# A change to a kernel

A Trainium2 kernel in Tile. Each change is traced through the code before it is run; then its result is given, and at the end why.

## The inputs

From the reference program:

~~~python
D_MODEL = 1024
BATCH = 1
SEQ = 512
DEPTH = 2
GRID_W = 64
CTX_LEN = 256
N_EVEN = (DEPTH + 1) // 2
N_ODD = DEPTH // 2
HEAD_DIM = 64
ATT_HEADS = D_MODEL // (2 * HEAD_DIM)
KV_HEADS = ATT_HEADS // 4
Q_DIM = ATT_HEADS * HEAD_DIM
KV_DIM = KV_HEADS * HEAD_DIM
ATT_COLS = Q_DIM + 2 * KV_DIM
WINDOW = 128
BLOCK = 128
SPAN = BLOCK + 2 * WINDOW
AXIS_DIM = HEAD_DIM // 2
ROPE_BASE = 10000.0
RWKV_N = 64
RWKV_HEADS = D_MODEL // (2 * RWKV_N)
RWKV_DIM = RWKV_HEADS * RWKV_N
DECAY_LORA = 64
ICLR_LORA = 64
GATE_LORA = 128
RWKV_COLS = 3 * RWKV_DIM + DECAY_LORA + ICLR_LORA + GATE_LORA
RWKV_SPLITS = [RWKV_DIM, 2 * RWKV_DIM, 3 * RWKV_DIM,
               3 * RWKV_DIM + DECAY_LORA, 3 * RWKV_DIM + DECAY_LORA + ICLR_LORA]
IN_COLS = ATT_COLS + RWKV_COLS
FOURIER_GROUPS = 4
D_FF = 4 * D_MODEL
N_MOD = 6
NORM_EPS = 1e-6
GN_EPS = 64e-5
NEG_INF = -1e30
kernel_name = "hybrid_swa_rwkv7_fnet_dit"
_drawn_inputs = setup_inputs
def setup_inputs(seed: int = 0) -> dict:
    key = jax.random.key(seed)
    ks = iter(jax.random.split(key, 40))
    nrm = lambda shape, s: jax.random.normal(next(ks), shape, jnp.float32) * s
    uni = lambda shape: jax.random.uniform(next(ks), shape, jnp.float32, 0.0, 0.6)
    D = D_MODEL
    return {
        "x": nrm((BATCH, SEQ, D), 1.0),
        "c": nrm((BATCH, D), 1.0),
        "ctx": nrm((BATCH, CTX_LEN, D), 1.0),
        "c_ctx": nrm((D,), 1.0),
        "ada_w": nrm((DEPTH, D, N_MOD * D), 0.5 * D ** -0.5),
        "ada_b": nrm((DEPTH, N_MOD * D), 0.01),
        "norm1_g": 1.0 + nrm((DEPTH, D), 0.02),
        "norm2_g": 1.0 + nrm((DEPTH, D), 0.02),
        "mix_w_in": nrm((N_EVEN, D, IN_COLS), D ** -0.5),
        "mix_w_out": nrm((N_EVEN, Q_DIM + RWKV_DIM, D), (Q_DIM + RWKV_DIM) ** -0.5),
        "attn_sink": nrm((N_EVEN, ATT_HEADS), 0.5),
        "shift_mu_prev": uni((N_EVEN, RWKV_COLS)),
        "shift_mu_next": uni((N_EVEN, RWKV_COLS)),
        "decay_w0": nrm((N_EVEN, 2, RWKV_DIM), 0.5),
        "decay_w2": nrm((N_EVEN, 2, DECAY_LORA, RWKV_DIM), 0.1),
        "iclr_a0": nrm((N_EVEN, 2, RWKV_DIM), 0.5),
        "iclr_a2": nrm((N_EVEN, 2, ICLR_LORA, RWKV_DIM), 0.1),
        "gate_g2": nrm((N_EVEN, GATE_LORA, RWKV_DIM), GATE_LORA ** -0.5),
        "key_kk": 0.85 + nrm((N_EVEN, RWKV_DIM), 0.05),
        "key_ka": 1.0 + nrm((N_EVEN, RWKV_DIM), 0.05),
        "bonus_rk": nrm((N_EVEN, RWKV_HEADS, RWKV_N), 0.1),
        "lnx_g": 1.0 + nrm((N_EVEN, RWKV_DIM), 0.02),
        "lnx_b": nrm((N_EVEN, RWKV_DIM), 0.01),
        "fourier_w_out": nrm((N_ODD, D, D), D ** -0.5),
        "mlp_w1": nrm((DEPTH, D, D_FF), D ** -0.5),
        "mlp_w2": nrm((DEPTH, D_FF, D), D_FF ** -0.5),
        "final_g": 1.0 + nrm((D,), 0.02),
    }
def setup_inputs(seed=0):
    import zlib
    import numpy as np
    out = dict(_drawn_inputs(seed))
    spreads = {}
    factors = {'ctx': 3.378,
     'norm1_g': 8.0,
     'norm2_g': 18.454,
     'attn_sink': 8.0,
     'decay_w2': 4.517,
     'key_kk': 200.0,
     'key_ka': 55.536,
     'lnx_g': 200.0,
     'lnx_b': 200.0,
     'final_g': 21.271,
     'decay_w0': 7.11,
     'iclr_a0': 6.245,
     'fourier_w_out': 4.443}
    for name, (base, spread) in spreads.items():
        noise = np.random.default_rng([zlib.crc32(name.encode()), seed]).standard_normal(out[name].shape)
        drawn = base * np.exp(spread * noise) if base else spread * noise
        out[name] = __import__('jax').numpy.asarray(drawn.astype(out[name].dtype))
    for name, factor in factors.items():
        out[name] = (out[name] * factor).astype(out[name].dtype)
    return out
~~~

## The kernel

This version passes the check below. Parts that the changes do not touch are left out, as marked.

~~~python
import numpy as np
import concourse.bass as bass
import concourse.tile as tile
from concourse import mybir
F32 = mybir.dt.float32
F32R = mybir.dt.float32r
AF = mybir.ActivationFunctionType
ALU = mybir.AluOpType
AX = mybir.AxisListType
PSUM = bass.MemoryType.PSUM
DRAM = bass.MemoryType.DRAM
D, T, C = 1024, 512, 256
SGB, STB = 10, 5
TC = T + C
# ... lines 15 to 81 left out
    for pp in range(128):
# ... lines 83 to 103 left out
def host(inp):
# ... lines 105 to 128 left out
    put("a0", col(f["iclr_a0"][0].reshape(-1)))
    put("kkk", col(f["key_kk"][0]))
    put("kka", col(f["key_ka"][0]))
    put("rk", col(f["bonus_rk"][0].reshape(-1)))
# ... lines 133 to 135 left out
    put("cc", np.concatenate([col(f["c"][0]), col(f["c_ctx"])], 1))
# ... lines 137 to 141 left out
    a0, a1 = f["ada_w"][0], f["ada_w"][1]
    r["adaA"] = np.stack([a0[:, o : o + 512].reshape(4, 2, 128, 512).transpose(0, 2, 1, 3).reshape(4, 128, 1024) for o in (0, 1024)])
    colT = lambda w, o: w[:, o : o + 128].T
    r["adaM"] = np.concatenate([a0[:, o : o + 256].reshape(2, 4, 128, 256).transpose(0, 2, 1, 3).reshape(2, 128, 1024) for o in (512, 1536)])
    r["adaT"] = np.stack([colT(a0, o + 128 * i) for i in range(2) for o in (768, 1792)])
    r["crow"] = np.concatenate([f["c"][0], f["c_ctx"]])[None]
    r["adaB"] = np.stack([colT(a0, 2048 + 128 * i) for i in range(32)] + [colT(a1, 128 * i) for i in range(48)])
    win = f["mix_w_in"][0]
    tiles = [win[:, rw + o : rw + o + 128] for o in order]
# ... lines 151 to 154 left out
    rows = [np.concatenate([wo[64 * j : 64 * j + 64], wo[256 + 64 * j : 320 + 64 * j]]) for j in range(4)]
    wo2 = np.concatenate(rows + [wo[512:]])
# ... lines 157 to 171 left out
def body(tc, I, out, dbg=None):
    nc = tc.nc
    from contextlib import ExitStack
    es = ExitStack()
    act, dve, pool, pe = nc.scalar, nc.vector, nc.gpsimd, nc.tensor
    const = es.enter_context(tc.tile_pool(name="const", bufs=1))
# ... lines 178 to 186 stand in the diff
    cst = const.tile([128, NC1], F32, name="cst")
    nc.scalar.dma_start(cst, I["cst"][:, :NC1])
    def K(name):
        a, b = _CST[name]
        return cst[:, a:b]
    ident = K("ident")
    ones1 = K("ones")
    identr = const.tile([128, 128], F32R, name="identr")
    act.copy(identr, ident)
    mSr = const.tile([128, 384], F32R, name="mSr")
    ngt = wp.tile([128, 384], F32, tag="st", bufs=STB, name="ngt")
    nc.scalar.dma_start(ngt, I["cst"][:, _CST["mS"][0] : _CST["mS"][1]])
# ... lines 199 to 208 left out
    dve.tensor_scalar(hb, vec[:, _VEC["w0"][0] : _VEC["a0"][1]], 0.5, None, ALU.mult)
# ... lines 210 to 218 left out
    act.activation(sg_, V(vec, "cc"), AF.Tanh, scale=0.5)
    dve.tensor_scalar(sg_, sg_, 0.5, 0.5, ALU.mult, ALU.add)
    for w in range(2):
        dve.tensor_tensor(sT[:, :, w], sg_[:, 8 * w : 8 * w + 8], V(vec, "cc", 8 * w, 8), ALU.mult)
    sB = const.tile([128, 1024], F32, name="sB")
    dmae = [nc.sync, nc.scalar]
    def hq(name):
        return h2("op", F32R, name=name)
    def loadh(ap):
        st = wp.tile([128, 512], F32, tag="st", bufs=STB, name="st")
        nc.sync.dma_start(st, ap)
        return st
    def split_w(parts, op=False):
        r = []
        for st in parts:
# ... lines 234 to 242 left out
    def load(ap):
        return [loadh(ap[:, 512 * o : 512 * o + 512]) for o in range(2)]
    def mm3(o, w, k, x, first, last):
        sl = slice(128 * (k % 4), 128 * (k % 4) + 128)
        whi, wlo = w[k // 4][0][:, sl], w[k // 4][1][:, sl]
        pe.matmul(o, whi, x[0], start=first, stop=False)
        pe.matmul(o, whi, x[1], start=False, stop=False)
        pe.matmul(o, wlo, x[0], start=False, stop=last)
    NI = {}
    def after(key):
        return tc.issue_after(NI[key].ins) if key else ExitStack()
    def norm_rows(pool_, xs, n, tag, pg="E", pt="E", eng=None, bcast=True):
        if isinstance(xs, dict):
            acc = [xs.pop("a"), xs.pop("q")]
        else:
            acc = None
            for k in range(8):
                sq = h2(pt, shape=(128, n), name="sq")
                act.activation(sq, xs[k], AF.Square)
                if acc is None:
                    acc = sq
                else:
                    a2 = h2(pt, shape=(128, n), name="sqa")
# ... lines 266 to 270 left out
        for i in range(nt):
            for j, a in enumerate(acc):
                NI["p1"] = pe.matmul(p1[:, i : i + 1], a[:, 128 * i : 128 * i + 128], ones1, start=j == 0, stop=j == len(acc) - 1)
# ... lines 274 to 276 left out
        pool.tensor_tensor(rs[:, :nt], ms[:, :nt], pw.to_broadcast([128, nt]), ALU.pow)
# ... lines 278 to 280 left out
        for i in range(nt):
            NI["p2"] = pe.matmul(p2[:, 128 * i : 128 * i + 128], rs[:, i : i + 1].to_broadcast([128, 128]), ident, start=True, stop=True)
        rb = h2(pg, shape=(128, n), name="rb")
        act.copy(rb, p2[:, :n])
        return rb
    def mod_split(pool_, x, rb, a, b, hi, lo, n, pg="E"):
        t = h2(pg, shape=(128, n), name="ht")
        dve.scalar_tensor_tensor(t, x, a, rb, ALU.mult, ALU.mult)
# ... lines 289 to 299 stand in the diff
    def ada_bg(upto):
        while ada_state["i"] < upto:
# ... lines 302 to 308 stand in the diff
                    act.activation(st, st, AF.Identity, accum_out=ad2[:, i, u : u + 1])
                else:
                    dve.tensor_tensor_reduce(st, st, su, 1.0, col if u else V(vec, "adb", i), ALU.mult, ALU.add, col)
            ada_state["i"] += 1
            if i == NPA - 1:
                pool.tensor_tensor(adv[:, :NPA], ad2[:, :, 0], ad2[:, :, 1], ALU.add)
                pool.tensor_tensor(adv[:, :NPA], adv[:, :NPA], V(vec, "adb", 0, NPA), ALU.add)
    p1 = ExitStack()
    H = es.enter_context(tc.tile_pool(name="H", bufs=1, reuse_waits="tile"))
    HB = {"E": 8, "op": 24, "sg": SGB, "ed": 4}
    def h2(tag, dt=F32, shape=(128, 512), name="h2"):
        return H.tile(list(shape), dt, tag=tag, bufs=HB[tag], name=name)
    wpn = [0]
    def wpg(dt=F32, shape=(128, 512), name="wpg"):
        wpn[0] += 1
        return wp.tile(list(shape), dt, tag=("whi", "wlo")[wpn[0] % 2], bufs=3, name=name)
    def sub(t, base, dims):
        a = t[:]
        return bass.AP(tensor=a.tensor, offset=a.offset + base, ap=[a.ap[0]] + dims)
    es0 = ExitStack()
    P0 = es0.enter_context(tc.tile_pool(name="P0", bufs=1, reuse_waits="tile"))
    GRP = 3
    st0, xs, cs_, wg = [], [], [], []
    for g in range(2):
        for i in range(4):
            for k in range(2):
                st = h2("op", name="st0")
                nc.sync.dma_start(st, I["adaA"][g, i][:, 512 * k : 512 * k + 512])
                st0.append(st)
        if g == 0:
            for k in range(8):
                t = h2("sg", name=f"x{k}")
                nc.sync.dma_start(t, I["xT"][k])
                xs.append(t)
    mark("ada0")
    bc = lambda c, n: c.unsqueeze(2).to_broadcast([128, n, 2])
    def arow(w, n, pt, pa, mats):
        for k in range(8):
            pe.matmul(pa[0:2, 0 : 128 * n], sT[:, k, :], mats[k], start=(k == 0), stop=(k == 7))
        row = h2("op", shape=(2, 128 * n), name="row")
        act.copy(row, pa[0:2, 0 : 128 * n])
        for u in range(n):
            pe.transpose(pt[:, w, u, :], row[:, 128 * u : 128 * u + 128], ident[0:2, 0:2])
    def aab(pt, j, n):
        js = slice(j, j + n)
# ... lines 354 to 356 left out
    pt = pst("iv", (128, 2, 4, 2))
    arow(0, 4, pt, pst("ch"), st0[0:8])
    rbx = norm_rows(P0, xs, T, "rk", "op")
    arow(1, 4, pt, pst("ch"), st0[8:16])
    aab(pt, 0, 4)
    for m in range(GRP):
        w = []
        for st in load(I["win"][m]):
            hi = P0.tile([128, 512], F32R, tag="gh", bufs=2 * GRP, name="gh")
            lo = P0.tile([128, 512], F32R, tag="gl", bufs=2 * GRP, name="gl")
# ... lines 367 to 370 left out
    for k in range(8):
        t = P0.tile([128, C], F32, name=f"c{k}")
        nc.sync.dma_start(t, I["cT"][k])
        cs_.append(t)
    adaT = []
    sC = P0.tile([128, 1024], F32, name="sC")
# ... lines 377 to 387 stand in the diff
    hx, hc = [], []
    gl_ = [pst("mm") for m in range(GRP)]
    gc_ = [pst(t) for t in ("rk", "ch", "ch")]
    def gctx(m):
        return gc_[m][:, :C]
    def lat(j):
        hi, lo = h2("op", F32R, name="hhi"), h2("op", F32R, name="hlo")
        mod_split(P0, xs[j], rbx, AB0[:, j, 2:3], AB0[:, j, 0:1], hi, lo, T, "op")
        hx.append((hi, lo))
        for m in range(GRP):
            mm3(gl_[m], wg[m], j, hx[j], j == 0, j == 7)
    hct = []
    def con(j):
        if j % 2 == 0:
            hct.append((h2("E", F32R, (128, 2, C), "hchi"), h2("E", F32R, (128, 2, C), "hclo")))
# ... lines 403 to 405 left out
        act.activation(h, h, AF.Identity, scale=AB0[:, j, 3:4], bias=AB0[:, j, 1:2])
# ... lines 407 to 409 left out
        for m in range(GRP):
            mm3(gctx(m), wg[m], j, hc[j], j == 0, j == 7)
    sums = P0.tile([128, 4, 4], F32, name="sums")
    def asum(i, w, eng):
        o = sums[:, i // 2, 2 * (i % 2) + w : 2 * (i % 2) + w + 1]
        if eng is dve:
            jd = P0.tile([128, 1024], F32, tag="jd", bufs=1, name="jd")
            dve.tensor_tensor_reduce(jd, adaT[4 + i], (sB, sC)[w], 1.0, 0.0, ALU.mult, ALU.add, o)
        else:
            jk = P0.tile([128, 1024], F32, tag="jk", bufs=2, name="jk")
            pool.tensor_tensor(jk, adaT[4 + i], (sB, sC)[w], ALU.mult)
            act.activation(jk, jk, AF.Identity, accum_out=o)
# ... lines 422 to 426 left out
    for j in range(4):
        lat(j)
    pt = pst("iv", (128, 2, 2, 2))
    for w in range(2):
        arow(w, 2, pt, pst("rk"), [adaT[2 * w + k // 4][:, 256 * (k % 4) : 256 * (k % 4) + 256] for k in range(8)])
    aab(pt, 4, 2)
    rbc = norm_rows(P0, cs_, C, "rk", "op", eng=pool)
    for j in range(4):
        con(j)
    for j in (4, 5):
        lat(j)
# ... lines 438 to 445 left out
    for j in (6, 7):
        lat(j)
# ... lines 448 to 453 left out
    P = p1.enter_context(tc.tile_pool(name="P", bufs=1, reuse_waits="tile"))
    def z3(name="z3", dt=F32, shape=(128, TC)):
        return P.tile(list(shape), dt, tag="z3", bufs=5, name=name)
    def p4(shape, name="p4", dt=F32):
        return P.tile(list(shape), dt, tag="p4", bufs=2, name=name)
    def cpg(name, shape=(128, 512)):
        return P.tile(list(shape), F32, tag="cp", bufs=7, name=name)
    def inproj(m, ctx=True):
        if m < GRP:
            return gl_[m], gctx(m)
        mark(f'proj{m}')
# ... lines 465 to 471 stand in the diff
            for k in range(8):
                mm3(pc[:, :C], w, k, hc[k], k == 0, k == 7)
        return pl, pc
    def shifted(m, z, pl, pc=None):
# ... lines 476 to 482 stand in the diff
    SPL = {}
    def spill(kind, hp, z, w0=0):
        if kind not in SPL:
            SPL[kind] = dr.tile([6, 128, 4, 128], F32, name=f"spl_{kind}")
        nc.sync.dma_start(SPL[kind][w0:, :, hp, :].rearrange("w p t -> p w t"), z.rearrange("p (w t) -> p w t", t=128))
    def page(kind, w, alloc):
        t = alloc(shape=(128, 4, 128), name="pg" + kind)
        nc.sync.dma_start(t, SPL[kind][w])
        return t
    def key(hp, pl, pc):
        mark(f"key{hp}")
        k = shifted(1 + hp, z3("k"), pl, pc)
        spill("k", hp, k)
        kr = z3("kr")
        act.activation(kr, k, AF.Copy, scale=V(vec, "kkk", hp))
        sq = z3("sq")
        act.activation(sq, kr, AF.Square)
        pn = pst("iv")
        for i in range(6):
            pe.matmul(pn[:, 2 * i : 2 * i + 2], sq[:, 128 * i : 128 * i + 128], K("hind"), start=True, stop=True)
        ns = P.tile([128, 12], F32, tag="ns", bufs=2, name="ns")
        dve.tensor_scalar(ns, pn[:, 0:12], 1e-12, None, ALU.add)
# ... lines 505 to 511 stand in the diff
                    pe.matmul(pb[64 * hh : 64 * hh + 64, 128 * i : 128 * i + 128], nr[:, q + hh : q + hh + 1].to_broadcast([128, 64]), ident, start=True, stop=True)
            dve.tensor_tensor(kr[:, off : off + n], kr[:, off : off + n], pb[:, :n], ALU.mult)
        spill("kk", hp, kr)
    X1 = [h2("sg", F32R, (128, 2, C), "X1c"), h2("sg", F32R, name="X1l0"), h2("sg", F32R, name="X1l1")]
    X2 = [h2("sg", F32R, (128, C), "X2c"), h2("sg", F32R, name="X2l")]
    x1 = lambda a, lat: X1[1 + a][:] if lat else X1[0][:, a, :]
    def lowrank(pl, pc):
        mark("lowrank")
        zl = shifted(0, z3("zl"), pl, pc)
        act.activation(zl[0:64, :], zl[0:64, :], AF.Tanh)
        for lat, o, n in ((0, 0, C), (1, C, T)):
            z = zl[:, o : o + n]
            act.copy(x1(0, lat)[0:64], z[0:64])
            act.copy(x1(0, lat)[64:128], z[0:64])
            act.copy(x1(1, lat)[64:128], z[64:128])
            act.copy(x1(1, lat)[0:64], z[64:128])
            dve.tensor_tensor(X2[lat][0:64], z[0:64], x1(0, lat)[0:64], ALU.subtract)
            dve.tensor_tensor(X2[lat][64:128], z[64:128], x1(1, lat)[64:128], ALU.subtract)
    def lora(hp):
        mark(f"lora{hp}")
        L_ = h2("sg", F32R, (128, 2, 256), f"LW{hp}")
        st = wp.tile([128, 2, 256], F32, tag="st", bufs=STB, name="lwst")
        nc.sync.dma_start(st, I["lw"][hp])
        hi = wp.tile([128, 2, 256], F32R, tag="whi", bufs=3, name="lwhi")
        act.copy(hi, st)
        for a, (h_, l_) in enumerate(((0, 64), (64, 0))):
            act.copy(L_[h_ : h_ + 64, a, :], st[h_ : h_ + 64, a, :])
            dve.tensor_tensor(L_[l_ : l_ + 64, a, :], st[l_ : l_ + 64, a, :], hi[l_ : l_ + 64, a, :], ALU.subtract)
        for a in range(2):
            r = slice(0, 64) if a == 0 else slice(64, 128)
            for d in range(2):
# ... lines 543 to 551 stand in the diff
                spill(f"th{a}{d}", hp, th)
    HW = ((0, 1), (1, 0), (2, 5), (3, 4), (4, 3), (5, 2))
    def c64(t):
        return t.rearrange("p h (c t) -> p (h c) t", t=64)
    class Ops:
        pass
    def sgp(**kw):
        return h2("sg", **kw)
    def prep(i):
        mark(f"prep{i}")
        o = Ops()
        o.GQ, o.PR, o.wc = [[], []], [[], []], []
        lat = i >= 2
        for d in range(2):
            w = HW[i][d]
            th, kk = page(f"th0{d}", w, sgp), page("kk", w, sgp)
            L = sgp(shape=(128, 4, 128), name="L")
            r = page("r", w, sgp) if lat else None
            ta, k = page(f"th1{d}", w, sgp), page("k", w, sgp)
# ... lines 571 to 576 left out
            act.activation(W, L, AF.Exp, scale=-KAPPA)
            iW = L
            act.activation(iW, L, AF.Exp, scale=KAPPA)
            wc = P.tile([128, 4, 2], F32, tag="wc", bufs=6, name="wc")
# ... lines 581 to 583 left out
            for c in range(2):
                cs = slice(64 * c, 64 * c + 64)
                if lat:
                    p_ = h2("op", shape=(128, 4, 128), name="pr")
                else:
                    if c == 0:
                        p2 = h2("ed", shape=(128, 2, 4, 64), name="pr")
# ... lines 591 to 598 left out
                if lat:
                    pool.tensor_tensor(p_[:, :, 64:128], r[:, :, cs], W3, ALU.mult)
                o.PR[d].append(p_)
# ... lines 602 to 607 left out
            for c in range(2):
                cs = slice(64 * c, 64 * c + 64)
                gq = h2("op", shape=(128, 4, 128), name="gq")
# ... lines 611 to 613 left out
        o.wcs = P.tile([128, 2, 2, 4], F32, tag="wcs", bufs=3, name="wcs")
        for d in range(2):
            src = o.wc[d].rearrange("p h c -> p c h")
            pool.tensor_copy(o.wcs[:, :, d, :], src if d == 0 else src[:, ::-1, :])
        return o
    def chunkmats(i, o):
        mark(f"EB{i}")
        lat = i >= 2
        wd = 128 if lat else 64
        o.AB = [P.tile([128, 2, 4, 2, 64], F32, tag="ab", bufs=6, name="ab") for d in range(2)]
        o.ED, o.NAT = [{}, {}], [{}, {}]
        for j in range(2):
            for d in range(2):
                c = j if d == 0 else 1 - j
                if lat:
                    ed = h2("sg", shape=(128, 4, 2, 64), name="ed")
                for hh in range(2):
                    rows = slice(64 * hh, 64 * hh + 64)
                    p = pst("rk", (128, 4, 128))
                    for hp in range(4):
                        pe.matmul(p[:, hp, :wd], o.GQ[d][c][rows, hp, :], o.PR[d][c][rows, hp, :wd], start=True, stop=True)
                    mk = K("mAB")[:, 64 * d : 64 * d + 64].unsqueeze(1).to_broadcast([128, 4, 64])
                    dve.tensor_tensor(o.AB[d][:, c, :, hh, :], p[:, :, 0:64], mk, ALU.mult)
                    if lat:
                        mk = K("mED")[:, 64 * d : 64 * d + 64].unsqueeze(1).to_broadcast([128, 4, 64])
                        dve.tensor_tensor(ed[:, :, hh, :], p[:, :, 64:128], mk, ALU.mult)
                if lat:
                    nc.sync.dma_start(edd[i - 2, d, c], ed)
    edd = dr.tile([4, 2, 2, 128, 4, 2, 64], F32, name="edd")
    def load_ed(i, o):
        for j in range(2):
            for d in range(2):
                c = j if d == 0 else 1 - j
                o.ED[d][c] = h2("ed", shape=(128, 4, 2, 64), name="edl")
                nc.sync.dma_start(o.ED[d][c], edd[i - 2, d, c])
    def naturals(i, o):
        mark(f"nat{i}")
        for j in range(2):
            for d in range(2):
# ... lines 653 to 656 left out
                for hp in range(4):
                    act.activation(gq[:, hp, :], gq[:, hp, :], AF.Copy, scale=o.wc[d][:, hp, c : c + 1])
                nat = gq.rearrange("p h t -> p (h t)")
                p = pst("rk")
                for hp in range(4):
# ... lines 662 to 675 stand in the diff
            qo = 64 if d == 0 else 0
            for b in range(2):
                nc.sync.dma_start(Dg[d, b].rearrange("p (i t) -> i p t", t=32), ABf[d][qo + 32 * b : qo + 32 * b + 32, :, 32 * b : 32 * b + 32])
            Df = Dg[d].rearrange("b p e -> (b p) e")
            for u in range(2):
                if d:
                    nc.sync.dma_start(Mt[rows(u, d), :], Df)
                else:
                    nc.sync.dma_start(M[rows(u, d), :], Df[:, 0:512])
            if d == 0:
                nc.sync.dma_start(Mt[rows(1, 0), 0:496], Df[:, 528:1024])
        def part(t, r, o, dims):
            a = t[r, o : o + 1]
            return bass.AP(tensor=a.tensor, offset=a.offset, ap=[a.ap[0]] + dims)
        by_row, by_col = [[32, 16], [1, 16]], [[1, 16], [32, 16]]
        for u in range(2):
            r = rows(u, 1)
            act.copy(part(M, r, 0, by_row), part(Mt, r, 528 * u, by_col))
# ... lines 694 to 706 stand in the diff
                    dve.tensor_tensor(sub(tt, m * m * m * w, [[m * m, m], [m, m], [1, m]]), sub(a[0], a[1] + s * w, [[32, m], [0, m], [1, m]]),
                                      sub(b[0], b[1] + sb_ * w, [[0, m], [1, m], [rb_, m]]), ALU.mult)
                out_ = sub(pp, 0, [[m * m, n], [m, m], [1, m]]) if step == 0 else sub(R, m, [[s, n], [32, m], [1, m]])
# ... lines 710 to 729 stand in the diff
        act.copy(R3[0:64, 0:16, 24:32], oh[64:128])
        RT = tt
        act.copy(RT[0:64].rearrange("p (i t) -> p i t", t=32), R[0:64].rearrange("p (i t) -> p t i", t=32))
        D2 = dr.tile([2, 2, 16, 32, 32], F32, tag="D2", bufs=2, name="D2")
        D3 = dr.tile([2, 16, 32, 32], F32, tag="D3", bufs=2, name="D3")
        nc.sync.dma_start(D2[0].rearrange("b p i t -> (b p) (i t)"), R[0:32, :])
        nc.sync.dma_start(D3[1].rearrange("p i t -> p (i t)"), R[48:64, :])
        nc.sync.dma_start(D2[1].rearrange("b p i t -> (b p) (i t)"), RT[32:64, :])
        nc.sync.dma_start(D3[0].rearrange("p i t -> p (i t)"), RT[0:16, :])
        Xs = Fm = P.tile([128, 16, 32], F32, tag="Xs", bufs=1, name="Xs")
# ... lines 740 to 745 left out
        p = pst("iv", (128, 16, 32))
# ... lines 747 to 750 left out
        dve.tensor_copy(Fm[0:32], p[0:32])
        p = pst("iv", (128, 16, 32))
        for s in range(16):
            pe.matmul(p[64:96, s, :], Fm[96:128, s, :], ABf[0][96:128, s, 32:64], start=True, stop=True)
            pe.matmul(p[32:64, s, :], Fm[0:32, s, :], ABf[1][0:32, s, 0:32], start=True, stop=True)
# ... lines 756 to 789 stand in the diff
        pu = pst("ch", (128, 4, 2, 64))
        for hp in range(4):
            for hh in range(2):
                for d in range(2):
                    pe.matmul(pu[Qr[d], hp, hh, :], o.AB[d][Qr[d], cc[d], hp, hh, :], zs[Qr[d], hp, hh, :], start=True, stop=True)
        puf = pu.rearrange("p a b t -> p (a b t)")
        act.activation(vu[0][Qr[0], :], puf[Qr[0], :], AF.Copy, scale=-1.0)
        dve.tensor_scalar(vu[1][Qr[1], :], puf[Qr[1], :], -1.0, None, ALU.mult)
        Sn = None
        if not last:
            Sn = Sbd[SS["i"] % 2]
            SS["i"] += 1
            psn = pst("ch", (128, 2, 4, 64))
            for hp in range(4):
                for d in range(2):
                    for hh in range(2):
# ... lines 806 to 829 stand in the diff
            for d in range(2):
                w = HW[i][d]
                if w not in y:
                    y[w] = h2("E", shape=(128, 4, 128), name="y")
                ysl = y[w][:, :, 64 * cc[d] : 64 * cc[d] + 64]
                if i >= 4:
                    dve.tensor_tensor(ysl, ysl, py[:, d], ALU.add)
# ... lines 837 to 845 stand in the diff
    def stp(shape=(128, 512), name="st"):
        return wp.tile(list(shape), F32, tag="st", bufs=STB, name=name)
    csn = []
    def rope(zq, writes):
        p = pst("mm")
        pe.matmul(p, K("perm"), zq, start=True, stop=True)
        t = z3("rt", shape=(128, T))
# ... lines 853 to 858 left out
    def rope_tables():
        csn.extend((stp(name="cos"), stp(name="sin")))
        nc.sync.dma_start(csn[0], I["cst"][:, _CST["cos"][0] : _CST["cos"][1]])
        nc.sync.dma_start(csn[1], I["cst"][:, _CST["sin"][0] : _CST["sin"][1]])
    def attk(pl, pc):
        mark("attk")
        kz, kc, kl = h2("sg", name="kz"), h2("sg", shape=(128, C), name="kc"), h2("sg", name="kl")
        act.copy(kz, pl)
        act.copy(kc, pc[:, :C])
        rope(kz, [(kl, slice(0, T))])
        kfz.append(((kc, 0, C), (kl, C, T)))
    def attv(pl, pc):
        mark("attv")
        vc, vl = h2("sg", shape=(128, C), name="vc"), h2("sg", name="vl")
        act.copy(vc, pc[:, :C])
        act.copy(vl, pl)
        for kv in range(2):
            a, b = (0, 64) if kv == 0 else (64, 0)
            kst, k2 = z3("kst", F32R), z3("k2", F32R)
            for kf, o, n in kfz[0]:
                sl = slice(o, o + n)
# ... lines 880 to 887 left out
        vn = z3("Vn", shape=(128, 6, 128))
        for g in range(2):
            p = pst("mm", (128, 4, 128))
            n = 4 if g == 0 else 2
            for u in range(n):
                q = 4 * g + u
                vz = vc[:, 128 * q : 128 * q + 128] if q < 2 else vl[:, 128 * q - C : 128 * q - C + 128]
                pe.transpose(p[:, u, :], vz, ident)
            act.copy(vn[:, 4 * g : 4 * g + n, :], p[:, :n, :])
        Vn.append(vn)
    qd = dr.tile([4, 128, 4, 128], F32, name="qd")
# ... lines 899 to 909 left out
        act.activation(zg, zg, AF.Tanh, scale=0.5)
# ... lines 911 to 914 left out
    at = {}
# ... lines 916 to 948 left out
                scr = wp.tile([128, 512], F32, tag="st", bufs=STB, name="scr")
# ... lines 950 to 957 left out
        act.activation(esk, esk, AF.Exp, scale=0.125)
# ... lines 959 to 969 left out
        at[b] = (Qst, Q2, esk)
    def attn2(b):
# ... lines 972 to 1004 left out
        pb = pst("mm")
# ... lines 1006 to 1018 left out
        for hp in range(4):
            dve.scalar_tensor_tensor(r[:, hp, :], r[:, hp, :], V(vec, "rk", hp), k[:, hp, :], ALU.mult, ALU.mult)
# ... lines 1021 to 1029 left out
    def outhalf(m, half, ins):
        w = split_w([loadh(I["wout"][m][:, 512 * half : 512 * half + 512])])
        p = pst("mm")
        for k in range(4):
            mm3(p, w, k, ins[k], k == 0, k == 3)
# ... lines 1035 to 1037 left out
    def outA(ms):
# ... lines 1039 to 1041 left out
        for m in ms:
            xo = h2("sg", name="xo")
            nc.sync.dma_start(xo, I["xT"][m])
# ... lines 1045 to 1049 left out
    def read(w):
        mark("read")
        if not rws:
            rws.extend((hq("rwhi"), hq("rwlo")) for hp in range(4))
            g2.append(cpg("g2"))
            nc.sync.dma_start(g2[0], I["g2"])
        zg = cpg("zg", (128, 128))
        nc.sync.dma_start(zg, zgd[w - 2])
        bon = cpg("bon", (128, 4, 128))
        nc.sync.dma_start(bon, bond[w - 2])
        pcn = pst("rk", (128, 4, 128))
# ... lines 1061 to 1063 left out
        y2 = cpg("y2", (128, 4, 128))
        act.activation(y2, pcn, AF.Square)
        pvv = pst("ch")
        for hp in range(4):
            pe.matmul(pvv[:, 2 * hp : 2 * hp + 2], y2[:, hp, :], K("hind"), start=True, stop=True)
        vs = P.tile([128, 8], F32, tag="vs", bufs=2, name="vs")
        dve.tensor_scalar(vs, pvv[:, 0:8], 1.0 / 64, 64e-5, ALU.mult, ALU.add)
        vr = P.tile([128, 8], F32, tag="vr", bufs=2, name="vr")
        pool.tensor_tensor(vr, vs, pw.to_broadcast([128, 8]), ALU.pow)
        pbv = pst("rk", (128, 4, 128))
        for hp in range(4):
            for hh in range(2):
                pe.matmul(pbv[64 * hh : 64 * hh + 64, hp, :], vr[:, 2 * hp + hh : 2 * hp + hh + 1].to_broadcast([128, 64]), ident, start=True, stop=True)
        p = pst("ch", (128, 4, 128))
        for hp in range(4):
            pe.matmul(p[:, hp, :], g2[0][:, 128 * hp : 128 * hp + 128], zg, start=True, stop=True)
        for hp in range(4):
            dve.scalar_tensor_tensor(yc[:, hp, :], yc[:, hp, :], V(vec, "lng", hp), pbv[:, hp, :], ALU.mult, ALU.mult)
            dve.scalar_tensor_tensor(yc[:, hp, :], yc[:, hp, :], V(vec, "lnb", hp), bon[:, hp, :], ALU.add, ALU.add)
        dve.tensor_tensor(yc, yc, p, ALU.mult)
        sl = slice(128 * (w - 2), 128 * (w - 1))
        for hp in range(4):
# ... lines 1086 to 1096 stand in the diff
    O = {}
    PC, PI, PS = 0, 0, 0
    def pri(n):
        return tc.high_priority(offset=n) if n else ExitStack()
    def stage(i):
        with pri(PS):
            O[i] = prep(i)
            chunkmats(i, O[i])
            naturals(i, O[i])
    def invert(i):
        with pri(PI):
            inverse(i, O[i])
# ... lines 1109 to 1120 stand in the diff
        while late:
            late.pop(0)()
    def qtile(j):
        tile_(16 + j, lambda pl, pc: qproj(j, pl), ctx=False)
    fill = {
# ... lines 1126 to 1132 left out
    late.append(lambda: stage(1))
    rope_tables()
    late.append(lambda: invert(1))
    for j in range(4):
        qtile(j)
    tile_(13, lambda pl, pc: gproj(pl), ctx=False)
    tile_(14, attk)
    tile_(15, attv)
    flush()
# ... lines 1142 to 1153 stand in the diff
        for f in fill[i]:
            f()
        del O[i]
        ada_bg(14 + 2 * i)
    for w in (2, 5):
        read(w)
    ada_bg(24)
# ... lines 1161 to 1166 stand in the diff
    SQ = {}
    SQP = []
    def squares(x, k):
        sq = SQP[0].tile([128, 512], F32, tag="sqa" if k == 0 else "sq", bufs=1 if k == 0 else 2, name="sq") if SQP else h2("E", name="sq")
        act.activation(sq, x, AF.Square)
# ... lines 1172 to 1177 left out
    def scaled(x, ai, k):
        a = AM[:, ai, k : k + 1]
        hi, lo = hq("uhi"), hq("ulo")
        act.activation(hi, x, AF.Copy, scale=a)
# ... lines 1182 to 1195 left out
    def xt(name):
        return h2("sg", name=name)
    def zq(name, dt=F32R, shape=(128, 512)):
        return Q.tile(list(shape), dt, tag="zq", bufs=34, name=name)
    def tq(name, shape=(128, 512)):
        return h2("E", shape=shape, name=name)
# ... lines 1202 to 1208 left out
    def mlp(l, xs, ai, sh, gt, nxt):
# ... lines 1210 to 1212 left out
        rb = norm_rows(Q, SQ, T, "rk")
        gs = []
        for f in range(NG):
            st = load(I["w1"][l, f])
            pr = [tq("wb") for u in range(2)]
            for u in range(2):
                b = adv[:, sh + 4 * u : sh + 4 * u + 4].unsqueeze(2).to_broadcast([128, 4, 128])
# ... lines 1220 to 1228 left out
            pb = pst("rk")
# ... lines 1230 to 1239 left out
        for half in range(2):
            zs = []
# ... lines 1242 to 1311 left out
        st = load(I["fw"][m])
# ... lines 1313 to 1318 left out
        for st in fou["w", m]:
# ... lines 1320 to 1333 left out
    AB = {}
    for gp in range(2):
        for t in range(4):
            p = pst(("mm", "mm", "mm", "ch", "ch", "iv", "mm", "mm")[4 * gp + t], (128, 2, 256))
            with after("p1" if 4 * gp + t >= IB else None):
                for gi in range(2):
                    g = 2 * gp + gi
                    for k in range(2):
                        hi, lo = hs[2 * g + k]
                        sl = slice(128 * t, 128 * t + 128)
                        ch, cl = cshi[:, 256 * k : 256 * k + 256], cslo[:, 256 * k : 256 * k + 256]
# ... lines 1345 to 1361 left out
    for g in range(4):
        pp = pst("mm"), pst("mm")
# ... lines 1364 to 1396 left out
        fst = wp.tile([4, 512], F32, tag="st", bufs=STB, name="fst")
# ... lines 1398 to 1402 left out
    for m in range(8):
# ... lines 1404 to 1407 left out
        pq, pp = pst("mm"), pst("mm")
# ... lines 1409 to 1434 left out
        act.activation(y, x, AF.Copy, scale=V(vec, "fg", m))
# ... lines 1436 to 1481 left out
def kernel(**inputs):
# ... lines 1483 to 1486 left out
    I = {k: nc.dram_tensor(k + "_in", a.shape, F32, kind="ExternalInput").ap() for k, a in arrays.items()}
# ... lines 1488 to 1493 left out
~~~

## The check

Each version is built for the chip and then run in the instruction-level simulator with its race detector on. The run must end, and the outputs must be finite and agree with the reference within bounds. A version can fail by a data race, a semaphore race, a deadlock, NaN or inf, wrong values, a read of memory that it has not written, or a refusal by the build. The simulator fills memory that was never written with NaN and refuses most reads of bytes that still belong to an earlier tile. Tile gives a tile its slot at its first write; tiles of one tag take their slots in the order in which the code first writes them, while other ready work may be reordered; a deadlock over slots is found when the kernel is built. The race detector takes semaphore waits and drains, with what follows from them, as order. Queue order serves between TensorE's matmuls and transposes, except in the row-tile case below; on another engine it does not order a compute instruction's write after an earlier compute instruction's read, whatever the distance. It also counts as data races, when nothing orders them, two engines on one PSUM bank and 32-partition quadrant, reads included; two matmuls from different row tiles of one tiling mode into one bank and quadrant; and two Pool instructions in which different Q7 cores both read or both write the same 16 partitions, the cores being counted from each operand's start partition. A wait on an engine's compute instruction covers its earlier compute instructions. Most reads of SBUF or PSUM bytes last written under another tensor's name are refused, padding included.

## Change 1, to the kernel above

~~~diff
--- before.py
+++ after.py
@@ -178,9 +178,15 @@
     wp = es.enter_context(tc.tile_pool(name="wp", bufs=1))
     ps = es.enter_context(tc.tile_pool(name="ps", bufs=1, space=PSUM))
     dr = es.enter_context(tc.tile_pool(name="dr", bufs=1, space=DRAM))
+    WARM = {}
+    PH = [""]
     PSB = {"mm": 3, "rk": 2, "ch": 2, "iv": 1}
     def pst(tag, shape=(128, 512), name="ps"):
-        return ps.tile(list(shape), F32, tag=tag, bufs=PSB[tag], name=name)
+        p = ps.tile(list(shape), F32, tag=tag, bufs=PSB[tag], name=name)
+        for _ in range(WARM.get((PH[0], tag), 0)):
+            a = p[:]
+            pe.matmul(bass.AP(tensor=a.tensor, offset=a.offset, ap=[a.ap[0], [1, 512]]), identr, identr.unsqueeze(1).to_broadcast([128, 4, 128]), start=True, stop=True)
+        return p
     vec = const.tile([128, NV], F32, name="vec")
     nc.sync.dma_start(vec, I["vec"])
     NC1 = _CST["cos"][0]
@@ -289,11 +295,20 @@
         act.activation(hi, t, AF.Identity, bias=b)
         dve.scalar_tensor_tensor(lo, t, b, hi, ALU.add, ALU.subtract)
     def mark(name):
+        PH[0] = name.rstrip("0123456789") if not name.startswith("attn") else name
         if dbg is not None and "_marks" in dbg:
             dbg["_marks"].append((int(nc.get_next_instruction_name().split("-")[1]), name))
     def dump(name, ap):
         if dbg and name in dbg:
             nc.sync.dma_start(dbg[name], ap)
+    def silu_row(t, w, tmp):
+        nc.sync.dma_start(t, I["crow"][:, 1024 * w : 1024 * w + 1024].to_broadcast([128, 1024]))
+        n = 1024 // len(tmp)
+        for u, sr in enumerate(tmp):
+            tu = t[:, n * u : n * u + n]
+            act.activation(sr, tu, AF.Tanh, scale=0.5)
+            dve.tensor_scalar(sr, sr, 0.5, 0.5, ALU.mult, ALU.add)
+            dve.tensor_tensor(tu, sr, tu, ALU.mult)
     ada_state = {"i": 0}
     NPA = 24
     ad2 = const.tile([128, NPA, 2], F32, name="ad2")
@@ -302,7 +317,11 @@
             i = ada_state["i"]
             col = adv[:, i : i + 1]
             for u in range(2):
-                st = loadh(I["adaB"][i][:, 512 * u : 512 * u + 512])
+                if i < NPA:
+                    st = cpg("ada")
+                    nc.sync.dma_start(st, I["adaB"][i][:, 512 * u : 512 * u + 512])
+                else:
+                    st = loadh(I["adaB"][i][:, 512 * u : 512 * u + 512])
                 su = sB[:, 512 * u : 512 * u + 512]
                 if i < NPA:
                     pool.tensor_tensor(st, st, su, ALU.mult)
@@ -377,11 +396,7 @@
     for i in range(8):
         if i == 4:
             for w, t in ((0, sB), (1, sC)):
-                nc.sync.dma_start(t, I["crow"][:, 1024 * w : 1024 * w + 1024].to_broadcast([128, 1024]))
-                sr = P0.tile([128, 1024], F32, tag="jk", bufs=2, name="sr")
-                act.activation(sr, t, AF.Tanh, scale=0.5)
-                dve.tensor_scalar(sr, sr, 0.5, 0.5, ALU.mult, ALU.add)
-                dve.tensor_tensor(t, sr, t, ALU.mult)
+                silu_row(t, w, [P0.tile([128, 1024], F32, tag="jk", bufs=2, name="sr")])
         st = P0.tile([128, 1024], F32, tag="st0", bufs=6, name="st0")
         nc.sync.dma_start(st, I["adaM"][i] if i < 4 else I["adaT"][i - 4])
         adaT.append(st)
@@ -465,7 +480,8 @@
         w = split_w(load(I["win"][m]))
         pl = pst("mm")
         for k in range(8):
-            mm3(pl, w, k, hx[k], k == 0, k == 7)
+            with after(("lora", m - LT, k) if ("lora", m - LT, k) in NI else None):
+                mm3(pl, w, k, hx[k], k == 0, k == 7)
         pc = None
         if ctx:
             pc = pst("ch" if m < 14 else "mm")
@@ -476,7 +492,7 @@
         ctx = pc is not None
         mp, mn, mc = V(vec, "mup", m), V(vec, "mun", m), mcf[:, m : m + 1]
         for p, off, n in (((pc, 0, C),) if ctx else ()) + ((pl, C if ctx else 0, T),):
-            act.activation(z[:, off : off + n], p[:, :n], AF.Identity, scale=mc)
+            NI["sh"] = act.activation(z[:, off : off + n], p[:, :n], AF.Identity, scale=mc)
             dve.scalar_tensor_tensor(z[:, off + 1 : off + n], p[:, : n - 1], mp, z[:, off + 1 : off + n], ALU.mult, ALU.add)
             dve.scalar_tensor_tensor(z[:, off : off + n - 1], p[:, 1:n], mn, z[:, off : off + n - 1], ALU.mult, ALU.add)
         return z
@@ -505,7 +521,7 @@
         nr = P.tile([128, 12], F32, tag="nr", bufs=2, name="nr")
         pool.tensor_tensor(nr, ns, pw.to_broadcast([128, 12]), ALU.pow)
         for off, n in ((0, C), (C, T)):
-            pb = pst("rk")
+            pb = pst(KPB)
             for i in range(n // 128):
                 q = (off // 128 + i) * 2
                 for hh in range(2):
@@ -543,9 +559,9 @@
                 cols = slice(128 * d, 128 * d + 128)
                 th = p4((128, TC), "th")
                 for lat, o, n in ((0, 0, C), (1, C, T)):
-                    p = pst("ch")
+                    p = pst("rk")
                     pe.matmul(p[:, :n], L_[:, a, cols], x1(a, lat), start=True, stop=False)
-                    pe.matmul(p[:, :n], L_[r, a, cols], X2[lat][r], start=False, stop=True)
+                    NI["lora", hp, 4 * a + 2 * d + lat] = pe.matmul(p[:, :n], L_[r, a, cols], X2[lat][r], start=False, stop=True)
                     act.activation(th[:, o : o + n], p[:, :n], AF.Tanh, scale=0.5, bias=hb[:, 8 * a + 4 * d + hp : 8 * a + 4 * d + hp + 1])
                 if a == 0:
                     dve.tensor_scalar(th, th, 0.5, 0.5, ALU.mult, ALU.add)
@@ -662,14 +678,19 @@
                     pe.transpose(p[:, 128 * hp : 128 * hp + 128], gq[:, hp, :], ident)
                 act.copy(nat, p)
                 o.NAT[d][c] = nat
+    I2 = ()
     Rt = P.tile([128, 1024], F32, name="Rt")
     pool.memset(Rt, 0.0)
     pool.memset(sub(Rt, 0, [[33, 32]]), 1.0)
     def inverse(i, o):
         mark(f"inv{i}")
         ABf = [o.AB[d].rearrange("p c h e t -> p (c h e) t") for d in range(2)]
-        Mp, tt = p4((128, 1024), "Minv"), p4((128, 1024), "Mt")
-        M, Mt = Mp[:, 0:512], tt
+        if i in I2:
+            M, Mb, tt = h2("E", name="Minv"), h2("E", name="Mb"), sB
+        else:
+            Mp, tt = p4((128, 1024), "Minv"), p4((128, 1024), "Mt")
+            M, Mb = Mp[:, 0:512], Mp[:, 512:1024]
+        Mt = tt
         Dg = dr.tile([2, 2, 16, 1024], F32, tag="Dg", bufs=2, name="Dg")
         rows = lambda u, d: slice(64 * u + 32 * d, 64 * u + 32 * d + 32)
         for d in (1, 0):
@@ -694,13 +715,13 @@
             act.copy(part(M, r, 16, by_row), part(Mt, r, 512, by_col))
         act.copy(part(M, rows(1, 0), 0, by_row), part(Mt, rows(1, 0), 0, by_row))
         R = Rt
-        dve.tensor_scalar(sub(R, 1, [[66, 8]]), sub(Mp, 1, [[66, 8]]), -1.0, None, ALU.mult)
+        dve.tensor_scalar(sub(R, 1, [[66, 8]]), sub(M, 1, [[66, 8]]), -1.0, None, ALU.mult)
         pp = P.tile([128, 128], F32, tag="pp", bufs=1, name="pp")
         for m in (2, 4, 8):
             n, s = 8 // m, 66 * m
             for step in range(2):
                 if step == 0:
-                    a, b, sb_, rb_ = (Mp, m), (R, 33 * m), s, 32
+                    a, b, sb_, rb_ = (M, m), (R, 33 * m), s, 32
                 else:
                     a, b, sb_, rb_ = (R, 0), (pp, 0), m * m, m
                 for w in range(n):
@@ -710,20 +731,20 @@
                 dve.tensor_reduce(out_, sub(tt, 0, [[m * m * m, n], [m * m, m], [m, m], [1, m]]), AX.X, ALU.add, negate=step == 0)
         lo_, up = slice(0, 64), slice(64, 128)
         Rl = R[:, 0:512].rearrange("p (i t) -> p i t", t=32)
-        Yh = Mp[:, 768:896].rearrange("p (i t) -> p i t", t=8)
-        Yb = Mp[:, 512:768].rearrange("p (i t) -> p i t", t=16)
-        oh = Mp[:, 896:1024].rearrange("p (i t) -> p i t", t=8)
+        Yh = Mb[:, 256:384].rearrange("p (i t) -> p i t", t=8)
+        Yb = Mb[:, 0:256].rearrange("p (i t) -> p i t", t=16)
+        oh = Mb[:, 384:512].rearrange("p (i t) -> p i t", t=8)
         act.copy(Yh[lo_], Rl[up, :, 0:8])
         act.copy(Yh[up], Rl[up, :, 8:16])
         act.copy(Yb[lo_], Rl[lo_, :, 0:16])
         act.copy(Yb[up], Rl[lo_, :, 0:16])
         act.copy(R[lo_, 512:1024].rearrange("p (i t) -> p i t", t=32)[:, :, 16:32], Rl[up, :, 0:16])
         for step in range(2):
-            a0, a1, b = (16, 32, 768) if step == 0 else (512, 16, None)
+            ma, a0, a1 = (M, 16, 32) if step == 0 else (Mb, 0, 16)
             for r0 in (0, 8):
-                dve.tensor_tensor(sub(tt, 0, [[128, 8], [16, 8], [1, 16]]), sub(Mp, a0 + a1 * r0, [[a1, 8], [0, 8], [1, 16]]),
-                                  sub(Mp, b, [[0, 8], [1, 8], [8, 16]]) if step == 0 else sub(pp, 0, [[0, 8], [1, 8], [8, 16]]), ALU.mult)
-                dve.tensor_reduce(sub(pp, 8 * r0, [[8, 8], [1, 8]]) if step == 0 else sub(Mp, 896 + 8 * r0, [[8, 8], [1, 8]]),
+                dve.tensor_tensor(sub(tt, 0, [[128, 8], [16, 8], [1, 16]]), sub(ma, a0 + a1 * r0, [[a1, 8], [0, 8], [1, 16]]),
+                                  sub(Mb, 256, [[0, 8], [1, 8], [8, 16]]) if step == 0 else sub(pp, 0, [[0, 8], [1, 8], [8, 16]]), ALU.mult)
+                dve.tensor_reduce(sub(pp, 8 * r0, [[8, 8], [1, 8]]) if step == 0 else sub(Mb, 384 + 8 * r0, [[8, 8], [1, 8]]),
                                   sub(tt, 0, [[128, 8], [16, 8], [1, 16]]), AX.X, ALU.add, negate=step == 0)
         R3 = R.rearrange("p (i t) -> p i t", t=32)
         dve.tensor_copy(R3[0:64, 0:16, 16:24], oh[0:64])
@@ -756,34 +777,30 @@
         act.activation(ABf[0][64:96, :, 32:64], p[64:96], AF.Copy, scale=-1.0)
         dve.tensor_scalar(ABf[1][32:64, :, 0:32], p[32:64], -1.0, None, ALU.mult)
     SS = {"S": None, "i": 0}
-    Sbd = [P.tile([128, 2, 4, 128], F32, name=f"Sbd{i}") for i in range(2)]
-    for t in Sbd:
-        pool.memset(t, 0.0)
+    Sbd = [P.tile([128, 2, 4, 64], F32, name=f"Sbd{i}") for i in range(2)]
     y = {}
-    def chain_step(i, j, o, vp):
+    def chain_step(i, j, o):
         mark(f"chain{i}")
         cc = (j, 1 - j)
         last = i == 5 and j == 1
         S = SS["S"]
         Gr = (slice(0, 64), slice(64, 128))
         Qr = (slice(64, 128), slice(0, 64))
-        pv = pst("ch")
-        for d in range(2):
-            for hp in range(4):
-                pe.matmul(pv[Gr[d], 128 * hp : 128 * hp + 128], vp[d][:, hp, 64 * cc[d] : 64 * cc[d] + 64], ident, start=True, stop=True)
         vu = [cpg("vu") for d in range(2)]
         for d in range(2):
             pool.memset(vu[d][Qr[d], :], 0.0)
-            act.copy(vu[d][Gr[d], :], pv[Gr[d], :])
+            nc.sync.dma_start(vu[d][Gr[d], :], vtd[HW[i][d], 64 * cc[d] : 64 * cc[d] + 64, :])
         hcol = lambda hp, hh: slice(128 * hp + 64 * hh, 128 * hp + 64 * hh + 64)
         pz = pst("ch", (128, 4, 2, 64))
         for hp in range(4):
             if S is not None:
-                for d in range(2):
-                    pe.matmul(pz[Qr[d], hp], o.PR[d][cc[d]][:, hp, 0:64], S[:, d, hp], start=True, stop=False)
+                for hh in range(2):
+                    for d in range(2):
+                        rows = slice(64 * hh, 64 * hh + 64)
+                        pe.matmul(pz[Qr[d], hp, hh, :], o.PR[d][cc[d]][rows, hp, 0:64], S[rows, d, hp, :], start=True, stop=False)
             for hh in range(2):
                 for d in range(2):
-                    pe.matmul(pz[Qr[d], hp, hh, :], o.AB[d][:, cc[d], hp, hh, :], vu[d][:, hcol(hp, hh)], start=S is None, stop=S is None or hh == 1)
+                    pe.matmul(pz[Qr[d], hp, hh, :], o.AB[d][:, cc[d], hp, hh, :], vu[d][:, hcol(hp, hh)], start=S is None, stop=True)
         zs = cpg("zs", (128, 4, 2, 64))
         act.copy(zs[:, 0:2], pz[:, 0:2])
         dve.tensor_copy(zs[:, 2:4], pz[:, 2:4])
@@ -806,24 +823,19 @@
                         rows = slice(64 * hh, 64 * hh + 64)
                         pe.matmul(psn[rows, d, hp, :], o.NAT[d][cc[d]][:, hcol(hp, hh)], vu[d][:, hcol(hp, hh)], start=True, stop=True)
             f8 = lambda t: t.rearrange("p d h t -> p (d h) t")
-            if S is not None:
+            if S is None:
+                act.copy(f8(Sn), f8(psn))
+            else:
                 tm = P.tile([128, 8, 64], F32, tag="tm", bufs=1, name="tm")
-                for hh in range(2):
-                    rows = slice(64 * hh, 64 * hh + 64)
-                    pool.tensor_tensor(tm[rows], f8(S)[rows, :, rows], o.wcs[rows, j].rearrange("p d h -> p (d h)").unsqueeze(2).to_broadcast([64, 8, 64]), ALU.mult)
-            for hh in range(2):
-                rows = slice(64 * hh, 64 * hh + 64)
-                if S is None:
-                    act.copy(f8(Sn)[rows, :, rows], f8(psn)[rows])
-                else:
-                    dve.tensor_tensor(f8(Sn)[rows, :, rows], f8(psn)[rows], tm[rows], ALU.add)
+                pool.tensor_tensor(tm, f8(S), o.wcs[:, j].rearrange("p d h -> p (d h)").unsqueeze(2).to_broadcast([128, 8, 64]), ALU.mult)
+                dve.tensor_tensor(f8(Sn), f8(psn), tm, ALU.add)
         if i >= 2:
             py = pst("ch", (128, 2, 4, 64))
             for hp in range(4):
                 for d in range(2):
                     for hh in range(2):
                         rows = slice(64 * hh, 64 * hh + 64)
-                        pe.matmul(py[rows, d, hp, :], S[:, d, hp, rows], o.PR[d][cc[d]][:, hp, 64:128], start=True, stop=False)
+                        pe.matmul(py[rows, d, hp, :], S[rows, d, hp, :], o.PR[d][cc[d]][rows, hp, 64:128], start=True, stop=False)
                     for hh in range(2):
                         rows = slice(64 * hh, 64 * hh + 64)
                         pe.matmul(py[rows, d, hp, :], vu[d][:, hcol(hp, hh)], o.ED[d][cc[d]][:, hp, hh, :], start=False, stop=True)
@@ -837,9 +849,18 @@
                 else:
                     act.copy(ysl, py[:, d])
         SS["S"] = Sn
+    vtd = dr.tile([6, 128, 512], F32, name="vtd")
     def vproj(hp, pl, pc):
         mark(f"vproj{hp}")
-        spill("v", hp, shifted(5 + hp, z3("v"), pl, pc))
+        v = shifted(5 + hp, z3("v"), pl, pc)
+        spill("v", hp, v)
+        vt = z3("vt", shape=(128, 6, 128))
+        for u0, n in ((0, 4), (4, 2)):
+            p = pst(VPS[u0 // 4], (128, 4, 128))
+            for u in range(n):
+                pe.transpose(p[:, u, :], v[:, 128 * (u0 + u) : 128 * (u0 + u) + 128], ident)
+            act.copy(vt[:, u0 : u0 + n, :], p[:, :n, :])
+        nc.sync.dma_start(vtd[:, :, 128 * hp : 128 * hp + 128].rearrange("w t c -> t w c"), vt)
     def rproj(hp, pl):
         mark("rproj")
         spill("r", hp, shifted(9 + hp, z3("r", shape=(128, T)), pl), 2)
@@ -1086,11 +1107,17 @@
             act.copy(rws[hp][0][:, sl], yc[:, hp, :])
             dve.tensor_tensor(rws[hp][1][:, sl], yc[:, hp, :], rws[hp][0][:, sl], ALU.subtract)
     late = []
-    ADM = range(9, 20)
+    LT = 3
+    S0 = 1
+    KPB = "iv"
+    VPS = "iv", "iv"
+    ADM = {m: 2 for m in [7,8,9,10,11,12,16,17,18,19,13,14]}
     def tile_(m, post, ctx=True):
+        if 0 <= m - LT < 4:
+            lora(m - LT)
         pr = inproj(m, ctx)
-        if m > 4:
-            ada_bg(min(ada_state["i"] + (2 if m in ADM else 1), 24))
+        with after("sh" if "sh" in NI else None):
+            ada_bg(min(ada_state["i"] + ADM.get(m, 0), 24))
         while late:
             late.pop(0)()
         late.append(lambda: post(*pr))
@@ -1109,12 +1136,11 @@
     tile_(0, lowrank)
     for hp in range(4):
         tile_(1 + hp, lambda pl, pc, hp=hp: key(hp, pl, pc))
-        late.append(lambda hp=hp: lora(hp))
-    tile_(5, lambda pl, pc: vproj(0, pl, pc))
-    late.append(lambda: stage(0))
-    late.append(lambda: invert(0))
-    for hp in range(1, 4):
+    for hp in range(4):
         tile_(5 + hp, lambda pl, pc, hp=hp: vproj(hp, pl, pc))
+        if hp == S0:
+            late.append(lambda: stage(0))
+            late.append(lambda: invert(0))
     for hp in range(4):
         tile_(9 + hp, lambda pl, pc, hp=hp: rproj(hp, pl), ctx=False)
     def flush():
@@ -1142,12 +1168,11 @@
     stage(2)
     invert(2)
     for i in range(6):
-        vp = [page("v", w, cpg) for w in HW[i]]
         if i >= 2:
             load_ed(i, O[i])
         for j in range(2):
             with pri(PC):
-                chain_step(i, j, O[i], vp)
+                chain_step(i, j, O[i])
         if i < 3:
             stage(i + 3)
             invert(i + 3)
@@ -1161,6 +1186,7 @@
     for j in range(4):
         dump(f"att{j}", att[j])
     mark("outproj")
+    silu_row(sB, 0, [h2("op", name="sr") for u in range(2)])
     def later_A(i, sc, g):
         dve.scalar_tensor_tensor(AM[:, i, :], adv[:, sc : sc + 8], 1.0, V(vec, g), ALU.add, ALU.mult)
     US = []
~~~

### Trace

1. Hunks in order.
- `pst`: a matmul loop driven by `WARM`; `PH` records the phase.
- `mark` sets `PH[0]`; the new helper `silu_row` writes `t` and its `tmp` tiles.
- `ada_bg`: for `i < NPA`, `st` comes from tag "cp" instead of "st".
- The P0 silu block becomes a `silu_row` call.
- `inproj`: `mm3` is issued after the `lora` matmuls through `after`.
- `shifted` records `NI["sh"]`.
- `key`: `pb` goes from "rk" to `KPB` = "iv".
- `lora`: `p` goes from "ch" to "rk"; matmuls are recorded in `NI`.
- `inverse`: `I2`, and `Mb` as a view of `Mp[:, 512:1024]`.
- `Sbd` shrinks from (128,2,4,128) to (128,2,4,64) and loses its memset.
- `chain_step`: `vu` is loaded from `vtd`; `pz` and `py` take 64-row matmuls; the `S` update is unsplit.
- `vproj` transposes `v` through "iv" into `vt` ("z3") and stores `vtd`.
- `tile_`: `lora(m - 3)` comes before `inproj`; new `ADM`; `stage(0)` moves.
- The `vp` pages are removed; `silu_row(sB, ...)` runs again at "outproj".

2. Inert hunks. `WARM = {}` gives `range(0)`, and `I2 = ()` always selects the else branch. `Mb` offsets: 512+256=768, 512+0=512, 512+384=896, equal to the old `Yh`, `Yb`, `oh`. `sub` takes `t[:]` and adds `a.offset`, so `sub(Mb, 256)` addresses column 768 with the same `a.ap[0]`. The second `silu_row` reloads `sB` by DMA and recomputes the same values in two 512-column halves, with "op" tiles of shape (128,512).

3. Is `lora` traced after its producers? `tile_(0)` queues `lowrank`; `tile_(1)` runs it in `while late`. `lora(0)` is at m=3 and `lora(3)` at m=6, so `X1` and `X2` are already written. `stage(0)` is queued at hp=1 (m=6) and runs in `tile_(7)`, after `key(3)` (in `tile_(5)`) and `lora(3)`. `prep(0)` pages only th, kk and k, all spilled by then. The `after` edge points from `mm3` k to `NI["lora", hp, k]`, k = 4a+2d+lat in 0..7, each traced earlier, so no cycle arises. "rk" has 2 slots and each `p` is released by its Tanh.

4. PSUM "iv" has one slot. In `key`, `pn` is last read by `dve.tensor_scalar(ns, pn[:, 0:12], ...)`; `pb` needs `nr`, which follows `ns`, so the slot is free in time. In `vproj` the second `p` waits for `act.copy` of the first. `vt` is 6×128 = 768 columns, the size of "z3"; `v` and `vt` use two of five slots. The "cp" tiles in `ada_bg` are released by the ScalarE `accum_out` pass; 12 entries × 2 = 24 = `NPA`.

5. `vu` values. `vtd[w, t, 128*hp + c]` is `v[c, 128*w + t]`, the same as the old `pv[t, 128*hp + c]`. All 6 windows × 4 column blocks are written by `vproj(3)` (in `tile_(9)`), long before the chain. The DMA fills `Gr[d]`, the memset `Qr[d]`: whole tile covered.

6. `S` coverage without the memset. `psn[rows, d, hp, :]` is written for hh 0,1, d 0,1, hp 0..3, all 128 partitions × 512 columns, so `act.copy(f8(Sn), f8(psn))` at (i=0, j=0) fills `Sbd[0]` wholly, and the add at (0,1) fills `Sbd[1]`. No unwritten read remains.

7. `pz` when `S is not None`, first at i=0, j=1. The tile is (128,4,2,64) fp32 = 2 KiB, one bank. For hp=0 the issue order is:
- a: hh=0, d=0: out partitions 64-127, columns 0-63, operands on rows 0-63, `start=True`
- b: hh=0, d=1: out partitions 0-63, columns 0-63, rows 0-63, `start=True`
- c: hh=1, d=0: out partitions 64-127, columns 64-127, rows 64-127, `start=True`
- e: hh=1, d=1: out partitions 0-63, columns 64-127, rows 64-127, `start=True`

Do a and c conflict? Both are K=64, M=64 matmuls, so one tiling mode. The Trainium skill's page "TensorE: Matmul & The Clock Gate" says the row position follows the operands' start partition: a is row tile 0, c is row tile 64. Both write the same bank, quadrants 2 and 3. The Trainium skill's page "PSUM — Partial Sum Buffer" states that different row tiles must not access one bank together and that software must synchronise them. Only b lies between them, on the same queue; Tile gives two TensorE instructions queue order only, the columns of a and c are disjoint so no data dependence exists, and the check does not accept queue order across row tiles. The pair b, e conflicts likewise in quadrants 0 and 1. The old code used K=128 operands (`o.PR[...][:, hp, 0:64]`, `S[:, d, hp]`) on a zero-padded `S`, with no row tile; `chunkmats` takes `p = pst("rk", ...)` afresh inside the `hh` loop. The new lines have neither protection: a data race.

8. Accumulation in the same loop. The same PSUM page says a `first_mm` matmul clears the written-bits of the entire bank on the quadrants it writes. c therefore clears the bits a set on columns 0-63, and e those of b. The following `pe.matmul(pz[Qr[d], hp, hh, :], o.AB..., start=S is None` has `start=False`, so for hh=0 it overwrites and the `PR·S` term is lost; hh=1 accumulates correctly. This repeats for hp 1..3 and through (5,1): 11 of 12 steps, half the heads. On a chip the result is finite but wrong, on every schedule. Step 7 is met during the run. If the builder refuses a group restarted in an open region, that check is not among the printed lines.

9. `py`, i ≥ 2. hh=0 has rows 0-63 writing partitions 0-63, hh=1 has rows 64-127 writing partitions 64-127: different row tiles, but different quadrants, so no conflict, and each `start=True` clears only its own quadrants before the `start=False` partner. The d=1 start clears bits of the finished d=0 group, whose data stays. The same quadrant split holds for `pu`.

10. Operands and space. The Pool multiply `tm = f8(S) * wcs` has all operands in SBUF from partition 0. The `dve.tensor_tensor` reads one PSUM input. `Sbd` frees 4 KiB per partition, and no tag gains slots. The removed `pv` takes one "ch" allocation and its waits away, which eases that tag.

11. Weighing. Two faults stand, both in the new `pz` loop at `chain_step(0, 1)`. The row-tile pair a/c into one bank and quadrant is unordered by construction and is reached while the simulation runs. The forecast is that the race detector stops the run at matmul c, unless an incidental semaphore wait orders those pairs.

Verdict before the run: it fails with a data race (chance of passing: 2 in 100).

### Result

The version failed with a data race.

~~~text
PsumBankConflict: PSUM bank conflict (core 0): PE WRITE(ps_3259) and the earlier PE WRITE(ps_3259) both use PSUM bank 2, partitions 64-95, and nothing orders them: the earlier instruction is PE instruction #1256 and engine PE is only synchronized with PE instructions through #1251. PSUM collision: two Tensor Engine matmuls from different row tiles (stationary operands at SBUF partitions 0 and 64, tiling mode 64x64) write the same PSUM bank quadrant (partitions 64-127 and 64-127) without ordering. The PE array runs different row tiles of one tiling mode concurrently; on trn2 this is NRT error 1004 (PSUM_COLLISION) at 4 or more fp32 columns per matmul and silently wrong sums at 1-2 columns.
Prior Instruction I-3260 :  PE Matmult wait:S[Activation_49]>=356 out=[dt.float32@ps_3259_set+32768:[[512, 64], [1, 64]]] in=[dt.float32@Sbd0_665_set:[[512, 64], [1, 64]], dt.float32@pr_1442_set+256:[[512, 64], [1, 64]]] start_tensor_calc=True stop_tensor_calc=False tile_size=(64, 64) tile_position=(0, 64) 
Current Instruction I-3262 :  PE Matmult out=[dt.float32@ps_3259_set+32832:[[512, 64], [1, 64]]] in=[dt.float32@Sbd0_665_set+32768:[[512, 64], [1, 64]], dt.float32@pr_1442_set+33024:[[512, 64], [1, 64]]] start_tensor_calc=True stop_tensor_calc=False tile_size=(64, 64) tile_position=(64, 64) 
~~~

## Trying a fix

Step 7 found this race: I-3260 and I-3262 are its a and c, stationary operands at partitions 0 and 64, bank 2, nothing ordering #1256. One bank per `hh` separates the row tiles and also cures step 8's lost sums, while the compact `Sbd` stays.

~~~diff
--- before.py
+++ after.py
@@ -792,17 +792,15 @@
             nc.sync.dma_start(vu[d][Gr[d], :], vtd[HW[i][d], 64 * cc[d] : 64 * cc[d] + 64, :])
         hcol = lambda hp, hh: slice(128 * hp + 64 * hh, 128 * hp + 64 * hh + 64)
-        pz = pst("ch", (128, 4, 2, 64))
-        for hp in range(4):
-            if S is not None:
-                for hh in range(2):
-                    for d in range(2):
-                        rows = slice(64 * hh, 64 * hh + 64)
-                        pe.matmul(pz[Qr[d], hp, hh, :], o.PR[d][cc[d]][rows, hp, 0:64], S[rows, d, hp, :], start=True, stop=False)
-            for hh in range(2):
+        pz = [pst("ch", (128, 4, 64)) for hh in range(2)]
+        for hh in range(2):
+            rows = slice(64 * hh, 64 * hh + 64)
+            for hp in range(4):
                 for d in range(2):
-                    pe.matmul(pz[Qr[d], hp, hh, :], o.AB[d][:, cc[d], hp, hh, :], vu[d][:, hcol(hp, hh)], start=S is None, stop=True)
+                    if S is not None:
+                        pe.matmul(pz[hh][Qr[d], hp, :], o.PR[d][cc[d]][rows, hp, 0:64], S[rows, d, hp, :], start=True, stop=False)
+                    pe.matmul(pz[hh][Qr[d], hp, :], o.AB[d][:, cc[d], hp, hh, :], vu[d][:, hcol(hp, hh)], start=S is None, stop=True)
         zs = cpg("zs", (128, 4, 2, 64))
-        act.copy(zs[:, 0:2], pz[:, 0:2])
-        dve.tensor_copy(zs[:, 2:4], pz[:, 2:4])
+        act.copy(zs[:, :, 0, :], pz[0])
+        dve.tensor_copy(zs[:, :, 1, :], pz[1])
         pu = pst("ch", (128, 4, 2, 64))
         for hp in range(4):
~~~

Each `pz` bank now receives 64-row matmuls from one row tile only, and each group finishes before the next `start=True` in its quadrants. Both "ch" slots are held at once, but the two copies into `zs` free them before `pu`, and no later "ch" tile is needed for those copies, so no slot deadlock should arise. The remaining risk is a fault after `chain_step(0, 1)`, in `py` or the `vtd` path. Chance of passing: 84 in 100.

The patched version passed the check.

The run confirms that one bank per `hh` removes the race and that the outputs agree with the reference; the patched version was not run on a chip. The patch cures the fault and keeps the compact `Sbd`, the 64-row matmuls and the `vtd` path. It gives up the single "ch" slot for `pz`: both slots are now held until the copies into `zs`. The printed lines show no second place to mend.

## Why change 1 failed

Queue order does not separate two TensorE writes from different row tiles of one tiling mode into one bank and quadrant; the check's rules say so, and the message repeats it. Before the change, 128-row operands on a zero-padded `Sbd` protected these lines.

A chip would be harmed: the Trainium skill's page "PSUM — Partial Sum Buffer" reports error 1004 for such a pair at 4 or more fp32 columns per matmul, and these write 64.

The trace in hindsight. Step 7 decided it, and it holds. The result settles step 8's doubt about a refusal by the builder, since the kernel was built and ran to this pair, and step 11's doubt about an incidental wait, since none orders it. The lost `PR·S` term of step 8 follows from the written-bit rule but was not run on its own; the patched version does not have this fault, because each `start=True` is followed by its `o.AB` partner before the next start in its bank and quadrants. Step 3's "no cycle arises" did not cover the "st" and "whi" slots that `lora` now takes ahead of `inproj`; the build found no deadlock.

To carry over. When a 128-row matmul on a zero-padded operand is split into 64-row matmuls, list each one's operand start partition against its output bank and quadrant: two row tiles of one tiling mode into one bank and quadrant need separate PSUM tiles, or a wait or an explicit drain between them. Also check that no `start=True` lands in a bank and quadrant where another group is still open.
